# A change to a kernel

A Trainium2 kernel in Tile for eight cores. Each change is traced through the code before it is run; then its result is given, and at the end why.

## The inputs

From the reference program:

~~~python
D_MODEL = 1024
BATCH = 1
SEQ = 256
DEPTH = 2
N_META = 16
CHUNK = 128
PAD = CHUNK
ROPE_THETA = 10000.0
EPS = 1e-6
LB_FLOOR = 1e-30
RET_HEADS = 4
RET_DK = 128
RET_DV = 256
HG_HEADS = 8
HG_DK = 128
HG_DV = 128
DA_HEADS = 8
DA_DH = 64
DA_DV = 2 * DA_DH
N_BRANCH = 3
BRANCH_WIDTH = 1024
D_FF = 2816
CONV_W = 3
Q_BLOCK = 128
MASK_VALUE = -1e30
RET_QK_W = RET_HEADS * RET_DK
RET_V_W = RET_HEADS * RET_DV
HG_K_W = HG_HEADS * HG_DK
HG_V_W = HG_HEADS * HG_DV
DA_QK_W = DA_HEADS * 2 * DA_DH
DA_V_W = DA_HEADS * DA_DV
IN_SPLITS = (RET_QK_W, RET_QK_W, RET_V_W, RET_V_W, HG_K_W, HG_K_W, HG_V_W, HG_V_W, DA_QK_W, DA_QK_W, DA_V_W, N_BRANCH * D_MODEL)
IN_WIDTH = sum(IN_SPLITS)
F32 = jnp.float32
kernel_name = 'hybrid_retention_hgrn2_diffattn_block'
_drawn_inputs = setup_float32
def setup_float32(seed: int = 0) -> dict:
    key = jax.random.key(0)
    ks = jax.random.split(key, 16)
    def nrm(k, shape, scale):
        return jax.random.normal(k, shape, F32) * scale
    return {
        'x': nrm(ks[0], (BATCH, SEQ, D_MODEL), 1.0),
        'meta': nrm(ks[1], (N_META, D_MODEL), 1.0),
        'norm_mix_g': 1.0 + nrm(ks[2], (DEPTH, D_MODEL), 0.02),
        'w_in': nrm(ks[3], (DEPTH, D_MODEL, IN_WIDTH), D_MODEL ** -0.5),
        'w_branch': nrm(ks[4], (DEPTH, N_BRANCH, BRANCH_WIDTH, D_MODEL), BRANCH_WIDTH ** -0.5),
        'w_out': nrm(ks[5], (DEPTH, D_MODEL, D_MODEL), D_MODEL ** -0.5),
        'hg_lb': nrm(ks[6], (DEPTH, HG_K_W), 0.1),
        'da_lambda': nrm(ks[7], (DEPTH, 4, DA_DH), 0.1),
        'da_subln_g': 1.0 + nrm(ks[8], (DEPTH, DA_DV), 0.02),
        'norm_ffn_g': 1.0 + nrm(ks[9], (DEPTH, D_MODEL), 0.02),
        'w_ffn_in': nrm(ks[10], (DEPTH, D_MODEL, 2 * D_FF), D_MODEL ** -0.5),
        'ffn_conv_w': nrm(ks[11], (DEPTH, CONV_W, 2 * D_FF), CONV_W ** -0.5),
        'ffn_conv_b': nrm(ks[12], (DEPTH, 2 * D_FF), 0.01),
        'w_ffn_out': nrm(ks[13], (DEPTH, D_FF, D_MODEL), D_FF ** -0.5),
        'norm_final_g': 1.0 + nrm(ks[14], (D_MODEL,), 0.02),
    }
def setup_float32(seed=0):
    import zlib
    import numpy as np
    out = dict(_drawn_inputs(seed))
    spreads = {}
    factors = {'da_subln_g': 4.753,
     'norm_ffn_g': 2.723,
     'ffn_conv_b': 5.683,
     'norm_final_g': 8.311,
     'hg_lb': 8.0}
    for name, (base, spread) in spreads.items():
        noise = np.random.default_rng([zlib.crc32(name.encode()), seed]).standard_normal(out[name].shape)
        drawn = base * np.exp(spread * noise) if base else spread * noise
        out[name] = __import__('jax').numpy.asarray(drawn.astype(out[name].dtype))
    for name, factor in factors.items():
        out[name] = (out[name] * factor).astype(out[name].dtype)
    return out
def setup_inputs():
    return {k: jnp.asarray(v).astype(jnp.bfloat16) for k, v in setup_float32(0).items()}
~~~

## The kernel

This version passes the check below. Parts that the changes do not touch are left out, as marked.

~~~python
import contextlib
import math
import numpy as np
import concourse.bass as bass
from concourse import mybir
T = 272
T0 = 14
DEPTH = 4
TOL = 150
BIAS = {"hg": 0, "da": 1500, "re": 3000, "rqk": 0}
NM = 16
TILES = [(0, 128), (128, 128), (256, 16)]
LEV = [1, 2, 4, 8, 16, 32, 64, 128, 256]
AX = ("core_a", "core_b", "hbm")
BF = mybir.dt.bfloat16
F32 = mybir.dt.float32
AF = mybir.ActivationFunctionType
OP = mybir.AluOpType
AXL = mybir.AxisListType
def input_shard_spec():
    return {
        "w_branch": (None, None, None, AX),
        "w_out": (None, None, AX),
        "w_ffn_out": (None, None, AX),
        "hg_lb": (None, AX),
    }
def _constants():
# ... lines 28 to 30 left out
    def rope(d):
        inv = 10000.0 ** (-np.arange(0, d, 2, dtype=np.float64) / d)
        ang = inv[:, None] * t[None, :]
        c, s = np.cos(ang), np.sin(ang)
        n = 128 // d
        return (
            np.concatenate([c, c] * n, 0),
            np.concatenate([s, s] * n, 0),
        )
    c1, s1 = rope(128)
    c2, s2 = rope(64)
# ... lines 42 to 50 left out
    hm = np.tile(m, (4, 1, 1)).astype(bf)
# ... lines 52 to 54 left out
        c0 = 0
# ... lines 56 to 64 left out
    def __init__(self, rec, kind, shape, dt, name):
        self.rec, self.kind, self.shape, self.dt, self.name = rec, kind, shape, dt, name
        self.real = None
        self.log = []
        self.uses = 0
        self.slot = None
    def __getitem__(self, idx):
        return View(self, (("idx", idx),), _box(self.shape, idx))
class View:
    def __init__(self, buf, chain, box):
        self.buf, self.chain, self.box = buf, chain, box
    def __getitem__(self, idx):
        return View(self.buf, self.chain + (("idx", idx),), self.box)
    def _m(self, name, *a, **k):
        return View(self.buf, self.chain + ((name, a, k),), self.box)
    def rearrange(self, *a, **k):
        return self._m("rearrange", *a, **k)
    def unsqueeze(self, *a, **k):
        return self._m("unsqueeze", *a, **k)
    def broadcast_to(self, *a, **k):
        return self._m("broadcast_to", *a, **k)
    def real(self):
        x = self.buf.real
        for c in self.chain:
            x = x[c[1]] if c[0] == "idx" else getattr(x, c[0])(*c[1], **c[2])
        return x
# ... lines 91 to 103 left out
def _hit(a, b):
    return all(x[0] < y[1] and y[0] < x[1] for x, y in zip(a, b))
def _res(x):
    return x.real() if isinstance(x, View) else x
class Dyn(View):
    def __init__(self, base, fn):
        super().__init__(base.buf, base.chain, base.box)
        self.fn = fn
    def real(self):
        return self.fn()
def _tile(a, kw):
    up = lambda n: 32 if n <= 32 else 64 if n <= 64 else 128
    k = kw.get("rhs", a[1] if len(a) > 1 else None)
    size = lambda v: v.box[0][1] - v.box[0][0]
    return (up(size(k)), up(size(a[0])))
class Op:
    __slots__ = ("alts", "preds", "succs", "bufs", "prio", "fin", "n", "lat", "bias", "dma", "pre", "pace", "send", "post", "tile")
LAT = {("PE", "S"): 197, ("PE", "V"): 197, ("S", "S"): 143, ("S", "V"): 142, ("V", "V"): 127, ("V", "S"): 128,
       ("S", "G"): 170, ("V", "G"): 155, ("PE", "PE"): 0}
WR = ("out", "accum_out")
class Rec:
    def __init__(self, engines, cap, filler):
        self.eng, self.cap, self.filler = engines, cap, filler
        self.ops, self.group = [], None
        self.slots = {}
    def buf(self, kind, shape, dt, name):
        return Buf(self, kind, list(shape), dt, name)
    def op(self, alts, reads, writes, lat=130, bias=0):
        o = Op()
        o.dma, o.pre, o.pace, o.send, o.tile = 0, 0, False, False, None
        o.alts, o.preds, o.succs, o.bufs, o.n, o.lat, o.bias = alts, set(), [], set(), len(self.ops), lat, bias
# ... lines 135 to 149 left out
        return o
    def dma_op(self, eng, run, reads, writes, cost, bias, issue=420, pre=650, post=1000, paced=False):
        o = self.op([(eng, issue, run)], reads, writes, lat=pre + cost + post, bias=bias)
        o.post = post
        o.dma, o.pre, o.pace = cost, pre, paced
        return o
    def _split(self, a, kw):
        r, w = [], []
        for i, x in enumerate(a):
            (w if i == 0 else r).append(x)
        for k, x in kw.items():
            (w if k in WR else r).append(x)
        return r, w
# ... lines 163 to 175 left out
    def _issue(self, nme, meth, a, kw):
        e = self.eng[nme]
        a2 = [_res(x) for x in a]
        k2 = {k: _res(v) for k, v in kw.items()}
        if meth == "copy":
            if nme == "S":
                return e.activation(k2["out"], k2["in_"], AF.Copy)
            return e.tensor_copy(**k2)
        if meth == "square":
            if nme == "S":
                return e.activation(k2["out"], k2["in_"], AF.Square)
            return e.tensor_tensor(out=k2["out"], in0=k2["in_"], in1=k2["in_"], op=OP.mult)
        return getattr(e, meth)(*a2, **k2)
    def begin(self):
        self.group = []
    def end(self):
        g, self.group = self.group, None
        r, w, c = [], [], 0
        for spec, meth, a, kw, cost in g:
            r1, w1 = self._split(a, kw)
            r += r1
            w += w1
            c += cost
        def run():
            for spec, meth, a, kw, cost in g:
                i = self._issue(spec, meth, a, kw)
            return i
        o = self.op([(g[0][0], c, run)], r, w)
        l = [_tile(x[2], x[3]) for x in g]
        o.tile = (l[0], l[-1], sum(x != y for x, y in zip(l, l[1:])))
    def plan(self, quiet=()):
# ... lines 207 to 219 left out
        dma, end = 0.0, 0.0
# ... lines 221 to 226 left out
        def rate(t):
            k = int((t + 1774) // 3413)
            if cols.get(k - 1, 0) < 3060:
                return 0.833
            return 0.513 if cols.get(k - 2, 0) >= 3060 else 0.42
        def spend(t, c):
            k = int((t + 1774) // 3413)
            cols[k] = cols.get(k, 0) + c
# ... lines 235 to 336 left out
    def emit(self, plan, alloc, pace):
        pools = {k: [alloc(k, i) for i in range(n)] for k, n in self.cap.items()}
        last = {}
        for o, e, fn, nf, slots, after in plan:
            for b, i in slots:
                t = pools[b.kind][i]
                b.real = t[b.dt] if isinstance(t, dict) else t
            if nf:
                self.filler(nf)
            inst = fn()
            last[o] = inst
            for a in after:
                if last.get(a) is not None:
                    pace(inst, last[a])
def kernel(tc, ins, outs):
# ... lines 352 to 361 left out
    with contextlib.ExitStack() as es:
# ... lines 363 to 370 left out
        NPS, NTF, NTB = 7, 12, 13
        fil = pp.tile([128, 512], F32, name="fil")
        fil_src = cp.tile([128, T], BF, name="fil_src")
        def filler(n):
            for _ in range(n):
                nc.tensor.matmul(fil[:, 0:128], lhsT=fil_src[:, 0:128], rhs=fil_src[:, 0:128], start=True, stop=True)
        R = Rec({"PE": nc.tensor, "V": nc.vector, "S": nc.scalar, "G": nc.gpsimd, "SY": nc.sync},
                {"ps": NPS, "tf": NTF, "tb": NTB}, filler)
        def alloc(kind, i):
            if kind == "ps":
                t = pp.tile([128, 512], F32, name=f"ps{i}")
                return {F32: t, BF: t[:].bitcast(BF)}
            return cp.tile([128, T], F32 if kind == "tf" else BF, name=f"{kind}{i}")
        def D(shape, dt, name):
            b = R.buf(None, shape, dt, name)
            b.real = cp.tile(list(shape), dt, name=name)
            return b
        def tf():
            return R.buf("tf", (128, T), F32, "tf")
        def tb():
            return R.buf("tb", (128, T), BF, "tb")
        def ps(dt=F32):
            return R.buf("ps", (128, 512 if dt == F32 else 1024), dt, "ps")
        def tt(out, a, b, op, n=T, fast=False, eng="V"):
            c = (70 + (0.52 if fast else 1.04) * n, 90 + 2.1 * n)
            R(eng, "tensor_tensor", out=out, in0=a, in1=b, op=op, cost=tuple(c[0] if x == "V" else c[1] for x in eng.split("|")))
        def ts(out, a, s1, op0, s2=None, op1=None, n=T, eng="V"):
            ap_ = isinstance(s1, View)
            cv = 70 + 60 * ap_ + (1.04 if a.buf.kind == "ps" else 0.52 if a.buf.dt == F32 else 0.26) * n
            kw = dict(out=out, in0=a, scalar1=s1, scalar2=s2, op0=op0)
            if op1 is not None:
                kw["op1"] = op1
            R(eng, "tensor_scalar", cost=tuple(cv if x == "V" else 120 + 2.7 * n for x in eng.split("|")), **kw)
        def stt(out, a, s, b, op0, op1, n=T):
            R("V", "scalar_tensor_tensor", out=out, in0=a, scalar=s, in1=b, op0=op0, op1=op1, cost=80 + 1.04 * n)
        def act(out, a, f, n=T, **kw):
            c = (52 if a.buf.kind == "ps" else 93) + 0.833 * n + sum(93 if isinstance(v, View) else 0 for v in kw.values())
            R("S", "activation", out, a, f, cost=c, **kw)
        def copy(out, a, n=T, eng="V|S"):
            R(eng, "copy", out=out, in_=a, cost=tuple(70 + 1.04 * n if x == "V" else 52 + 0.833 * n for x in eng.split("|")))
        def mm(out, lhsT, rhs, start, stop, n=T, least=26, **kw):
            R("PE", "matmul", out, lhsT=lhsT, rhs=rhs, start=start, stop=stop, skip_group_check=True,
              cost=0.5 * max(n, least), **kw)
        def tr(out, a, idn, n=128):
            R("PE", "transpose", out, a, idn, cost=0.5 * max(n, 16))
        def memset(x, v, eng="V", n=T):
            R(eng, "memset", x, v, cost=60 + 0.5 * n)
        def dma(out, src, cost=1500, eng="SY", bias=0, paced=False, after=None):
            def run():
                return R.eng[eng].dma_start(out=_res(out), in_=_res(src() if callable(src) else src))
            R.dma_op(eng, run, [src, after], [out], cost, bias, issue=1000 if eng == "G" else 420, paced=paced)
# ... lines 422 to 425 left out
        mats = D((128, 4, 128), BF, "mats")
        sm = D((8, 128), BF, "sm")
        cs = D((128, 4, T), BF, "cs")
        hm = D((128, 6, 32), BF, "hm")
# ... lines 430 to 434 left out
        ident, causal = mats[:, 0, :], mats[:, 3, :]
# ... lines 436 to 450 left out
        def load_pid():
            nonlocal pid
            pid = nc.sync.partition_id()
# ... lines 454 to 459 left out
        def aselect(out, src, op, fill):
            R("G", "affine_select", out=out, in_=src, pattern=[[-1, 128]], compare_op=op, fill=fill, base=0, channel_multiplier=1,
              cost=240)
            R.ops[-1].bias = 60000 if op == OP.is_equal else 30000
# ... lines 464 to 481 left out
        W = [dict(wbuf) for _ in range(2)]
# ... lines 483 to 486 left out
        def load_win(l):
            wi = ins["w_in"][l]
            def piece(dst, off):
                for a in ((0, 8),) if l == 0 else ((0, 4), (4, 8)):
                    dma(dst[:, a[0]:a[1]], lambda a=a: wi[128 * a[0]:128 * a[1], bass.ds(off(), 128)].rearrange("(k p) n -> p k n", p=128),
                        182 * (a[1] - a[0]), paced=l == 1)
            base = {"hgf": 4096, "hgq": 3072, "daq": 7168, "dak": 8192, "hgg": 6144, "reg": 2048,
                    "mg0": 10240, "mg1": 11264, "mg2": 12288}
            for nm in ("hgf", "hgq", "daq", "dak"):
                piece(W[l][nm][:], lambda b=base[nm]: pid * 128 + b)
            wv = W[l]["v"]
            piece(wv[:, :, 0:128], lambda: pid * 128 + 5120)
            piece(wv[:, :, 128:256], lambda: pid * 128 + 9216)
            piece(wv[:, :, 256:384], lambda: pid * 128 + 1024)
            piece(W[l]["rqk"][:], lambda: (pid % 2) * 512 + (pid // 2) * 128)
            for nm in ("hgg", "reg", "mg0", "mg1", "mg2"):
                piece(W[l][nm][:], lambda b=base[nm]: pid * 128 + b)
        def load_rest(l):
            for n in (1, 2, 0):
                dma(W[l]["b"][:, n], ins["w_branch"][l, n].rearrange("(p k) n -> p k n", k=8), 800, paced=True)
            dma(W[l]["o"][:, :], ins["w_out"][l].rearrange("(p k) n -> p k n", k=8), 800, paced=True)
            src = ins["w_ffn_out"][l].rearrange("(r c) n -> c r n", c=352)
            for i, n in ((0, 128), (1, 128), (2, 96)):
                for a in ((0, 4), (4, 8)):
                    dma(W[l]["2"][0:n, i, a[0]:a[1]], src[128 * i:128 * i + n, a[0]:a[1]], 182 * (a[1] - a[0]) * n // 128, paced=True)
        def load_wf(l):
            for h in range(2):
                for a in (0, 4):
                    dma(W[l]["f"][:, h, a:a + 4], lambda h=h, a=a: ins["w_ffn_in"][l, 128 * a:128 * a + 512, bass.ds(pid * 352 + 2816 * h, 352)].rearrange(
                        "(k p) n -> p k n", p=128), 1100, paced=True)
        load_win(0)
        dma(cs[:], cs_d[:, :, :], 850)
        dma(hm[:], hm_d[:, :, :], 270)
        dma(lamt[:].rearrange("p l a d -> p (l a d)"), ins["da_lambda"][:, :, :].flatten().rearrange("(p f) -> p f", p=1), 10, "G")
        dma(dec[:], lambda: dec_d[bass.ds(pid // 2, 1)].rearrange("a p q -> (a p) q"), 400)
# ... lines 522 to 524 left out
        for h in range(2):
            dma(cvr[h * 6:h * 6 + 6, 0:352],
                lambda h=h: ins["ffn_conv_w"][:, :, bass.ds(pid * 352 + 2816 * h, 352)].rearrange("l j n -> (l j) n"), 50)
            dma(cvr[12 + h * 2:14 + h * 2, 0:352], lambda h=h: ins["ffn_conv_b"][:, bass.ds(pid * 352 + 2816 * h, 352)], 50)
        load_rest(0)
        load_wf(0)
        ones_f = D((128, T), F32, "ones_f")
        memset(ones_f[:], 1.0)
        epsb = D((128, 1), F32, "epsb")
        memset(epsb[:], 1e-6)
        vt = [D((128, 384), BF, f"vt{j}") for j in range(3)]
        ret_at = D((128, 432), BF, "ret_at")
        wt = D((128, 432), BF, "wt")
        hD = D((128, 3, 128), BF, "hD")
        hO = D((128, 160), BF, "hO")
        q0, q1 = D((128, T), BF, "q0"), D((128, T), BF, "q1")
        q2 = D((128, 48), BF, "q2")
        ub = [D((128, 2 + T), BF, f"u{i}") for i in range(6)]
        for tl in (vt[2], ret_at, wt, hD, q0, q1, q2):
            memset(tl[:], 0.0, "G", 512)
        for u in ub:
            memset(u[:, 0:2], 0.0, "G", 2)
        smT = D((128, 8), F32, "smT")
        p = ps(BF)
        tr(p[:, 0:8], sm[:, :], mats[0:8, 0, 0:8], 8)
        R.ops[-1].bias = 50000
        copy(smT[:], p[:, 0:8], 8)
        D_Hg = D((128, 8, T), BF, "Hg")
        D_r, D_r2, D_rc = D((128, T), F32, "rstd"), D((128, T), F32, "rstd2"), D((128, 2), F32, "rcol")
        F = D((128, 9, T), BF, "F")
        rs = D((128, 2, 2), F32, "rs")
        sk = [F[:, 4 * i:4 * i + 4].rearrange("p a b -> p (a b)") for i in range(3 - 1)] + [F[:, 8]]
        mk = D((128, 16), F32, "mk")
        rq = D((128, 1), F32, "rq")
        R("V", "tensor_reduce", out=mk[:], in_=ident.rearrange("p (t a) -> p t a", a=8), axis=AXL.X, op=OP.add, cost=210)
        for i, xt in enumerate((x0, x1)):
            act(sk[i][:, 0:1024], xt[:], AF.Square, 1024, accum_out=rs[:, i, 0:1])
        act(sk[2][:, 0:128], xq[:], AF.Square, 128, accum_out=rq[:])
        for xt, (o, n) in zip((x0, x1, x2), TILES):
            for hf in range(2):
                p = ps(BF)
                R.begin()
                for k in range(4):
                    kk = 4 * hf + k
                    tr(p[:, 128 * k:128 * k + n], xt[0:n, 128 * kk:128 * kk + 128], mats[0:n, 0, 0:n], n)
                R.end()
                if o == 128 and hf == 1:
                    for k in range(4):
                        act(D_Hg[:, 4 + k, o:o + n], p[:, 128 * k:128 * k + n], AF.Copy, n, scale=smT[:, 4 + k:5 + k])
                    continue
                tt(D_Hg[:, 4 * hf:4 * hf + 4, o:o + n], p[:, 0:512].rearrange("p (k t) -> p k t", k=4)[:, :, 0:n],
                   smT[:, 4 * hf:4 * hf + 4].unsqueeze(2).broadcast_to([128, 4, n]), OP.mult, 4 * n)
        act(rs[:, :, 1], rs[:, :, 0], AF.Ln, 2, scale=1.0 / 1024, bias=epsb[:])
        act(D_rc[:], rs[:, :, 1], AF.Exp, 2, scale=-0.5)
        pr, dr = ps(), tf()
        for j in range(2):
            act(dr[:, 128 * j:128 * j + 128], ident, AF.Copy, 128, scale=D_rc[:, j:j + 1])
        R.begin()
        for j in range(2):
            mm(pr[:, 128 * j:128 * j + 128], ones_f[:, 0:128], dr[:, 128 * j:128 * j + 128], True, True, 512)
        R.end()
        copy(D_r[:, 0:256], pr[:, 0:256], 256)
        pr2, dr2 = ps(), tf()
        ts(dr2[:, 0:16], mk[:], rq[:], OP.mult, n=16)
        mm(pr2[:, 0:16], ones_f[:, 0:128], dr2[:, 0:16], True, True, 100)
        act(dr2[:, 16:32], pr2[:, 0:16], AF.Ln, 16, scale=1.0 / 1024, bias=epsb[:])
        act(D_r[:, 256:272], dr2[:, 16:32], AF.Exp, 16, scale=-0.5)
        p = ps(BF)
        R.begin()
        for xt, (o, n) in zip((x0, x1, x2), TILES):
            tr(p[:, o:o + n], Dyn(xt[0:n, :], lambda xt=xt, n=n: xt.real[0:n, :].rearrange("p (k d) -> p k d", k=8)[:, bass.ds(po_reg, 1), :].rearrange(
                "p a d -> p (a d)")), mats[0:n, 0, 0:n], n)
        R.end()
        copy(hown[:], p[:, 0:T])
        smT2 = D((128, 16), F32, "smT2")
        p = ps(BF)
        tr(p[:, 0:16], sm2[:, :], mats[0:16, 0, 0:16])
        copy(smT2[:], p[:, 0:16], 16)
        cz, sel2 = D((48, 16), F32, "cz"), D((48, 16), F32, "sel2")
        memset(cz[:], 0.0, "V", 16)
        memset(sel2[:], 0.0, "V", 16)
        for a in (0, 32):
            copy(cz[a:a + 16, :], mats[a:a + 16, 3, a:a + 16], 16, "V")
            copy(sel2[a:a + 16, :], mats[a:a + 16, 0, a:a + 16], 16, "V")
        lbc = D((128, 2, 3), F32, "lbc")
        for i, v in enumerate((1e-30, 1.0, -1.0)):
            memset(lbc[:, 0, i:i + 1], v, "V", 1)
        lt = D((128, 4), F32, "lt")
        tt(lt[:, 0:1], smT2[:, 1:2], smT2[:, 0:1], OP.subtract, 1)
        ts(lt[:, 0:1], lt[:, 0:1], -43.0, OP.max, n=1)
        act(lt[:, 1:2], lt[:, 0:1], AF.Exp, 1, scale=-1.0)
        ts(lt[:, 1:2], lt[:, 1:2], 1.0, OP.add, n=1)
        R("V", "reciprocal", out=lt[:, 2:3], in_=lt[:, 1:2], cost=70)
        ts(lbc[:, 1, 0:1], lt[:, 2:3], 1e-30, OP.max, n=1)
        ts(lbc[:, 1, 1:2], lt[:, 2:3], -1.0, OP.mult, 1.0, OP.add, n=1)
        ts(lbc[:, 1, 2:3], lt[:, 2:3], 1.0, OP.mult, -1.0, OP.add, n=1)
        lami = [0.8 - 0.6 * math.exp(-0.3 * l) for l in range(2)]
        lp = D((1, 2, 2, 64), F32, "lp")
        tt(lp[:], lamt[:, :, 0:4:2, :], lamt[:, :, 1:4:2, :], OP.mult, 256)
        ls, nl1 = D((1, 4), F32, "ls"), D((1, 2), F32, "nl1")
        R("V", "tensor_reduce", out=ls[:], in_=lp[:].rearrange("p a b c -> p (a b) c"), axis=AXL.X, op=OP.add, cost=340)
        act(ls[:], ls[:], AF.Exp, 4)
        nlam, sub = D((128, 2), F32, "nlam"), D((128, 2), F32, "sub")
        for l in range(2):
            stt(nl1[:, l:l + 1], ls[:, 2 * l + 1:2 * l + 2], -lami[l], ls[:, 2 * l:2 * l + 1], OP.add, OP.subtract, 1)
            ts(sub[:, l:l + 1], smT2[:, 2 + l:3 + l], 1.0 - lami[l], OP.mult, n=1)
        p = ps()
        mm(p[:, 0:2], ones_f[0:1, 0:128], nl1[:], True, True, 100)
        copy(nlam[:], p[:, 0:2], 2, "V")
        cvT = D((128, 3, 16), F32, "cvT")
        p = ps(BF)
        R.begin()
        for i in range(3):
            tr(p[:, 16 * i:16 * i + 16], cvr[:, 128 * i:128 * i + 128], mats[0:16, 0, 0:16], 16)
        R.end()
        copy(cvT[:].rearrange("p a b -> p (a b)"), p[:, 0:48], 48)
        dg = [D((128, 6, 3, 128), BF, f"dg{l}") for l in range(2)]
        def build_diag(l):
            for h in range(2):
                for i in range(3):
                    for j in range(3):
                        c = h * 6 + l * 3 + j
                        ts(dg[l][:, h * 3 + i, j, :], ident, cvT[:, i, c:c + 1], OP.mult, n=128, eng="V|G")
        coll = es.enter_context(tc.collective(replica_groups=groups, shared_outs=shared, sems=26))
        sem_it = iter(coll.sems)
        def bcast(dst, src, pat="R p f -> S p R f", cost=1547, bias=0, crit=True, **sizes):
            def run():
                sem = next(sem_it)
                inc = coll.remote_dma_broadcast_einops(_res(dst), _res(src), remote_sem=sem, repeat=pat,
                                                       sizes=sizes or None)
                coll.wait_inc(sem, inc, acquire=[_res(dst)])
            R.dma_op("G", run, [src], [dst], cost, bias, issue=60, pre=300, post=200).send = crit
        PERM = "R (a b) f -> S (R a) b f"
        def send_row(src, dst, c0=0):
            q_, pss = tb(), ps()
            tn = T - c0
            act(q_[:, c0:], src[:, c0:T], AF.Square, tn)
            mm(pss[0:1, c0:T], ones_bf[:, 0:1], q_[:, c0:], True, True, tn)
            row = rows[row_it[0] % 2]
            row_it[0] += 1
            copy(row[:, c0:], pss[0:1, c0:T], tn)
            bcast(dst[:, c0:], row[:, c0:], "R p f -> S (R p) f", 60, crit=dst is not Gs)
        def gather_ln(G_, lhs, width, c0=0):
            pr, ln = ps(), tf()
            mm(pr[:, c0:T], lhs, G_[:, c0:], True, True, T - c0)
            act(ln[:, c0:], pr[:, c0:T], AF.Ln, T - c0, scale=1.0 / width, bias=epsb[:])
            return ln
        def rcol(r):
            pc = ps()
            R.begin()
            for j, (o, n) in enumerate(TILES[:2]):
                mm(pc[0:n, j:j + 1], r[0:1, o:o + n], ones_f[0:1, 0:1], True, True, 100)
            R.end()
            copy(D_rc[:, 0:2], pc[:, 0:2], 2)
            return D_rc
        def proj(w, H, c0=0):
            p = ps()
            for hf in range(2):
                R.begin()
                for k in range(4 * hf, 4 * hf + 4):
                    mm(p[:, c0:T], w[:, k, :], H[:, k, c0:], k == 0, k == 7, T - c0)
                R.end()
            return p
        def nlsig(x, c0=0):
            e, L = tf(), tf()
            act(e[:, c0:], x[:, c0:T], AF.Exp, T - c0, scale=-1.0)
            act(L[:, c0:], e[:, c0:], AF.Ln, T - c0, bias=1.0)
            return L
        kf, hq = D((128, T), BF, "kf"), D((128, T), BF, "hq")
        csr = D((128, 4, T), BF, "csr")
        kd = D((128, T), BF, "kd")
        D_sq = F
        pm_, pc_ = D((128, 2, 6, 32), F32, "pm_"), D((128, 2, 32), F32, "pc_")
        pm2 = D((16, 5, 16), F32, "pm2")
        o_hg, o_da, o_re = (D((128, T), BF, f"o{i}") for i in range(3))
        P = [D((128, 2, 256), BF, f"P{j}") for j in range(2)]
        dgm = [D((128, 2, 128), BF, f"dgm{j}") for j in range(2)]
        sml = [[D((128, 2), F32, f"sml{j}{i}") for i in range(3)] for j in range(2)]
        s2, P2, dg2 = D((48, T), F32, "s2"), D((48, T), BF, "P2"), D((48, 16), BF, "dg2")
        nm2, sl2, ri2 = (D((48, 1), F32, f"s2{i}") for i in range(3))
        qkx = D((128, T), BF, "qkx")
        rows = [D((1, T), BF, f"row{i}") for i in range(2)]
        row_it = [0]
        sgb = [D((128, T), BF, f"mg{n}_s") for n in range(3)]
        yb, h1b, h1, h2b, h2 = D((128, T), BF, "yb"), D((128, T), BF, "h1b"), D((128, T), F32, "h1"), D((128, T), BF, "h2b"), D((128, T), F32, "h2")
        ab = [D((128, T), BF, f"a{i}") for i in range(3)]
        hg_ = D((128, T), F32, "hg_")
        hft = D((128, 2, 130), BF, "hft")
        hlo = D((128, T), BF, "hlo")
        wcol = [0, 272, 416]
        for l in range(2):
            w = W[l]
            c0 = T0 * l
            tn = T - c0
            xs = int(1547 * tn / T)
            if l == 0:
                Hg, r, rc = D_Hg, D_r, D_rc
            else:
                Hg, r = Gh, D_r
                act(r[:], gather_ln(Gq2, ones_bf[0:8, :], 1024)[:], AF.Exp, scale=-0.5)
                rc = rcol(r)
            p = proj(w["hgf"], Hg)
            fl = tf()
            tt(fl[:], p[:, :T], r[:], OP.mult)
            ts(fl[:], fl[:], -43.0, OP.max)
            L = nlsig(fl[:])
            sig, lf, cb = tf(), tf(), tf()
            act(sig[:], L[:], AF.Exp, scale=-1.0)
            act(lf[:], sig[:], AF.Ln, scale=lbc[:, l, 1:2], bias=lbc[:, l, 0:1])
            ts(kf[:], sig[:], lbc[:, l, 2:3], OP.mult, lbc[:, l, 1:2], OP.add)
            R("V", "tensor_tensor_scan", out=cb[:], data0=ones_f[:], data1=lf[:], initial=0.0, op0=OP.mult, op1=OP.add, cost=620)
            p = proj(w["hgq"], Hg)
            tt(hq[:], p[:, :T], r[:], OP.mult)
            for i in (2, 3, 0, 1):
                tt(csr[:, i], cs[:, i], r[:], OP.mult, eng="V|G")
            def roped(wname, pm, ti, outs_):
                p = proj(w[wname], Hg)
                qb = tb()
                copy(qb[:], p[:, :T])
                p2 = ps()
                mm(p2[:, :T], mats[:, pm, :], qb[:], True, True)
                t1, t2 = tb(), tb()
                tt(t1[:], qb[:], csr[:, ti], OP.mult, fast=True, eng="V|G")
                tt(t2[:], p2[:, :T], csr[:, ti + 1], OP.mult)
                for dst, lo, hi, a, b in outs_:
                    tt(dst, t1[lo:hi, a:b], t2[lo:hi, a:b], OP.add, n=b - a, fast=True)
            roped("daq", 2, 2, [(q0[0:64, :], 0, 64, 0, T), (q1[64:128, :], 64, 128, 0, T),
                                (q2[0:64, 0:16], 0, 64, 256, T), (q2[64:128, 32:48], 64, 128, 256, T)])
            roped("dak", 2, 2, [(kd[:], 0, 128, 0, T)])
            for j, (o, n) in enumerate(TILES[:2]):
                p = ps()
                for hf in range(4):
                    R.begin()
                    for k in range(2 * hf, 2 * hf + 2):
                        mm(p[0:n, 0:384], Hg[:, k, o:o + n], w["v"][:, k, :], k == 0, k == 7, 384)
                    R.end()
                act(vt[j][0:n, :], p[0:n, 0:384], AF.Copy, 384, scale=rc[0:n, j:j + 1])
            p = ps()
            R.begin()
            for c in range(3):
                for k in range(8):
                    mm(p[:, 16 * c:16 * c + 16], w["v"][:, k, 128 * c:128 * c + 128], Hg[:, k, 256:272], k == 0, k == 7, 16, least=50)
            R.end()
            v2 = tb()
            tt(v2[:, 0:48].rearrange("p (c t) -> p c t", c=3), p[:, 0:48].rearrange("p (c t) -> p c t", c=3),
               r[:, 256:272].unsqueeze(1).broadcast_to([128, 3, 16]), OP.mult, 48)
            p = ps(BF)
            R.begin()
            for c in range(3):
                tr(p[0:16, 128 * c:128 * c + 128], v2[:, 16 * c:16 * c + 16], ident)
            R.end()
            copy(vt[2][0:16, :], p[0:16, 0:384], 384)
            for li, m in enumerate(LEV):
                Dm, E = tf(), tb()
                if m <= 64:
                    nb = T // (2 * m)
                    full = nb * 2 * m
                    def sp(x):
                        return x.rearrange("p (b h m) -> p b h m", h=2, m=m)
                    cv, dv = sp(cb[:, 0:full]), sp(Dm[:, 0:full])
                    mid = cv[:, :, 0, m - 1:m].broadcast_to([128, nb, m])
                    tt(dv[:, :, 1, :], cv[:, :, 1, :], mid, OP.subtract, full // 2, eng="V|G")
                    tt(dv[:, :, 0, :], mid, cv[:, :, 0, :], OP.subtract, full // 2, eng="V|G")
                else:
                    full = min(2 * m, T)
                    ts(Dm[:, m:full], cb[:, m:full], cb[:, m - 1:m], OP.subtract, n=full - m)
                    ts(Dm[:, 0:m], cb[:, 0:m], cb[:, m - 1:m], OP.subtract, -1.0, OP.mult, n=m)
                act(E[:, 0:full], Dm[:, 0:full], AF.Exp, full)
                if m <= 64:
                    ev, fv, kv, qv = sp(E[:, 0:full]), sp(F[:, li, 0:full]), sp(kf[:, 0:full]), sp(hq[:, 0:full])
                    tt(fv[:, :, 0, :], ev[:, :, 0, :], kv[:, :, 0, :], OP.mult, full // 2, m > 1, "V|G")
                    tt(fv[:, :, 1, :], ev[:, :, 1, :], qv[:, :, 1, :], OP.mult, full // 2, m > 1, "V|G")
                else:
                    tt(F[:, li, 0:m], E[:, 0:m], kf[:, 0:m], OP.mult, m, True, "V|G")
                    tt(F[:, li, m:full], E[:, m:full], hq[:, m:full], OP.mult, full - m, True, "V|G")
            pd = ps()
            for v in range(6):
                def pick(a, b):
                    return (kf[:, a:b], hq[:, a:b]) if v == 0 else (F[:, v - 1, a:b], F[:, v - 1, a:b])
                R.begin()
                for j in range(2):
                    for g in range(4):
                        o = 128 * j + 32 * g
                        lt_, rt_ = pick(o, o + 32)
                        c = (j * 6 + v) * 32
                        mm(pd[32 * g:32 * g + 32, c:c + 32], lt_, rt_, True, True, 12, least=12, tile_position=(0, 32 * g))
                if v < 5:
                    lt_, rt_ = pick(256, 272)
                    mm(pd[0:16, 384 + 16 * v:400 + 16 * v], lt_, rt_, True, True, 12, least=12)
                R.end()
            tt(pm_[:], pd[:, 0:384].rearrange("p (j v q) -> p j v q", j=2, v=6),
               hm[:].unsqueeze(1).broadcast_to([128, 2, 6, 32]), OP.mult, 384)
            R("V", "tensor_reduce", out=pc_[:], in_=pm_[:].rearrange("p j v q -> p j q v"), axis=AXL.X, op=OP.add, cost=470)
            for g in range(4):
                copy(hD[32 * g:32 * g + 32, 0:2, 32 * g:32 * g + 32], pc_[32 * g:32 * g + 32], 64)
            tt(pm2[:], pd[0:16, 384:464].rearrange("p (v q) -> p v q", v=5), hm[0:16, 0:5, 0:16], OP.mult, 80)
            R("V", "tensor_reduce", out=hD[0:16, 2, 0:16], in_=pm2[:].rearrange("p v q -> p q v"), axis=AXL.X, op=OP.add, cost=150)
            po = ps()
            R.begin()
            for a in (0, 64, 128, 192):
                b = a % 128
                mm(po[b:b + 32, a + 32:a + 64], F[:, 5, a:a + 32], F[:, 5, a + 32:a + 64], True, True, 32, tile_position=(0, b))
            R.end()
            R.begin()
            for o in (0, 128):
                mm(po[0:64, o + 64:o + 128], F[:, 6, o:o + 64], F[:, 6, o + 64:o + 128], True, True, 64)
            R.end()
            R.begin()
            mm(po[:, 256:384], F[:, 7, 0:128], F[:, 7, 128:256], True, True, 128)
            mm(po[:, 384:400], F[:, 8, 0:128], F[:, 8, 256:272], True, True, 16)
            mm(po[:, 400:416], F[:, 8, 128:256], F[:, 8, 256:272], True, True, 16)
            R.end()
            pov = po[:, 0:256].rearrange("p (j q) -> p j q", j=2)
            copy(hD[0:64, 0:2, 64:128], pov[0:64, :, 64:128], 128)
            copy(hD[0:32, 0:2, 32:64], pov[0:32, :, 32:64], 64)
            copy(hD[64:96, 0:2, 96:128], pov[64:96, :, 96:128], 64)
            copy(hO[:], po[:, 256:416], 160)
            oh = ps()
            R.begin()
            for j, (o, n) in enumerate(TILES):
                mm(oh[:, o:o + n], vt[j][:, 0:128], hD[:, j, 0:n], j == 0, False, n)
            mm(oh[:, 128:272], vt[0][:, 0:128], hO[:, 0:144], False, False, 144)
            mm(oh[:, 256:272], vt[1][:, 0:128], hO[:, 144:160], False, True, 16)
            R.end()
            def sumsq(srcs):
                pss = ps()
                for i, s_ in enumerate(srcs):
                    q_ = tb()
                    act(q_[:], s_, AF.Square)
                    mm(pss[:, :T], ones_bf[:], q_[:], i == 0, i == len(srcs) - 1)
                ln = tf()
                act(ln[:], pss[:, :T], AF.Ln, scale=1.0 / (128 * len(srcs)), bias=epsb[:])
                return ln
            def gate(wname):
                p = proj(w[wname], Hg, c0)
                g_, gc = tb(), tb()
                tt(g_[:, c0:], p[:, c0:T], r[:, c0:], OP.mult, tn)
                ts(gc[:, c0:], g_[:, c0:], -43.0, OP.max, n=tn)
                return g_, nlsig(gc[:], c0)
            def gated(src, ln, gl, dst):
                ln, src, dst = (v[:, c0:T] for v in (ln, src, dst))
                g_, L = gl
                s_ = tb()
                L2 = tf()
                stt(L2[:, c0:T], ln, 0.5, L[:, c0:T], OP.mult, OP.add, tn)
                act(s_[:, c0:T], L2[:, c0:T], AF.Exp, tn, scale=-1.0)
                s3 = tb()
                tt(s3[:, c0:T], s_[:, c0:T], g_[:, c0:T], OP.mult, tn, fast=True)
                tt(dst, src, s3[:, c0:T], OP.mult, tn)
            ghg = gate("hgg")
            lnh = sumsq([oh[:, :T]])
            gated(oh, lnh, ghg, o_hg)
            bcast(Go[1][:, :, c0:], o_hg[:, c0:], PERM, cost=xs, crit=False, bias=BIAS["hg"], b=8)
            pw = ps()
            for j, (o, n) in enumerate(TILES):
                kn = o + n
                p = ps()
                if j < 2:
                    R.begin()
                    for m, qz in enumerate((q0, q1)):
                        mm(p[:, 256 * m:256 * m + kn], qz[:, o:o + n], kd[:, 0:kn], m == 0, False, kn)
                        mm(p[:, 256 * m + o:256 * m + kn], ident, causal, False, m == 1, 128)
                    R.end()
                    sv = p[:].rearrange("p (m k) -> p m k", m=2)[:, :, 0:kn]
                    nmx, sl, ri = sml[j]
                    R("V", "tensor_reduce", out=nmx[:], in_=sv, axis=AXL.X, op=OP.max, negate=True, cost=80 + 2.08 * kn)
                    ts(nmx[:], nmx[:], 0.125, OP.mult, n=2)
                    for m in range(2):
                        act(P[j][:, m, 0:kn], sv[:, m, :], AF.Exp, kn, bias=nmx[:, m:m + 1], scale=0.125, accum_out=sl[:, m:m + 1])
                    R("V", "reciprocal", out=ri[:], in_=sl[:], cost=80)
                    tt(ri[:, 1:2], ri[:, 1:2], nlam[:, l:l + 1], OP.mult, 1)
                    for m in range(2):
                        ts(dgm[j][:, m], ident, ri[:, m:m + 1], OP.mult, n=128)
                    R.begin()
                    for kb in range(j + 1):
                        c = wcol[kb] + o - TILES[kb][0]
                        for m in range(2):
                            mm(pw[:, c:c + 128], P[j][:, m, 128 * kb:128 * kb + 128], dgm[j][:, m], m == 0, m == 1, 128)
                    R.end()
                else:
                    mm(p[0:48, 0:T], q2[:], kd[:], True, True)
                    copy(s2[:, 0:256], p[0:48, 0:256], 256)
                    tt(s2[:, 256:272], p[0:48, 256:272], cz[:], OP.add, 16)
                    R("V", "tensor_reduce", out=nm2[:], in_=s2[:], axis=AXL.X, op=OP.max, negate=True, cost=350)
                    ts(nm2[:], nm2[:], 0.125, OP.mult, n=1)
                    act(P2[:], s2[:], AF.Exp, bias=nm2[:], scale=0.125, accum_out=sl2[:])
                    R("V", "reciprocal", out=ri2[:], in_=sl2[:], cost=80)
                    tt(ri2[32:48], ri2[32:48], nlam[32:48, l:l + 1], OP.mult, 1)
                    ts(dg2[:], sel2[:], ri2[:], OP.mult, n=16)
                    R.begin()
                    for kb, (ko, kn_) in enumerate(TILES):
                        c = wcol[kb] + o - ko
                        mm(pw[0:kn_, c:c + 16], P2[:, ko:ko + kn_], dg2[:], True, True, 16)
                    R.end()
            copy(wt[:, 0:272], pw[:, 0:272])
            copy(wt[:, 272:416], pw[:, 272:416], 144)
            copy(wt[0:16, 416:432], pw[0:16, 416:432], 16)
            def av(vcol, A):
                po_ = ps()
                R.begin()
                for j, (o, n) in enumerate(TILES):
                    mm(po_[:, o:T], vt[j][:, vcol:vcol + 128], A[:, wcol[j]:wcol[j] + T - o], j == 0, j == 2, T - o)
                R.end()
                return po_
            od = av(128, wt)
            lnd = sumsq([od[:, :T]])
            sd = tf()
            act(sd[:], lnd[:], AF.Exp, scale=-0.5)
            stt(o_da[:], od[:, :T], sub[:, l:l + 1], sd[:], OP.mult, OP.mult)
            bcast(Go[2][:, :, c0:], o_da[:, c0:], PERM, cost=xs, crit=False, bias=BIAS["da"], b=8)
            roped("rqk", 1, 0, [(qkx[:], 0, 128, 0, T)])
            bcast(Gr[:], qkx[:], crit=False, bias=BIAS["rqk"])
            psr = ps()
            R.begin()
            for j, (o, n) in enumerate(TILES):
                mm(psr[0:n, wcol[j]:wcol[j] + T - o], Dyn(Gr[:], lambda o=o, n=n: Gr.real[:, bass.ds(pk, 1), o:o + n].rearrange("p a t -> p (a t)")),
                   Dyn(Gr[:], lambda o=o: Gr.real[:, bass.ds(pq, 1), o:T].rearrange("p a t -> p (a t)")), True, True, T - o)
            R.end()
            tt(ret_at[:, 0:416], psr[:, 0:416], dec[:, 0:416], OP.mult, 416)
            tt(ret_at[0:16, 416:432], psr[0:16, 416:432], dec[0:16, 416:432], OP.mult, 16)
            or0 = av(256, ret_at)
            send_row(or0, Gs)
            lnr_ = gather_ln(Gs, sel[:], 256)
            grg = gate("reg")
            gated(or0, lnr_, grg, o_re)
            bcast(Go[0][:, :, c0:], o_re[:, c0:], PERM, cost=xs, crit=False, bias=BIAS["re"], b=8)
            for n in range(3):
                _, L = gate(f"mg{n}")
                act(sgb[n][:, c0:], L[:, c0:], AF.Exp, tn, scale=-1.0)
            if l == 0:
                load_win(1)
                load_rest(1)
            ys = []
            for n in (0, 2, 1):
                p = ps()
                R.begin()
                for k in range(8):
                    mm(p[:, c0:T], w["b"][:, n, k, :], Go[n][:, k, c0:], k == 0, k == 7, tn)
                R.end()
                y_ = tf()
                tt(y_[:, c0:], p[:, c0:T], sgb[n][:, c0:], OP.mult, tn)
                ys.append(y_)
            y2 = tf()
            tt(y2[:, c0:], ys[0][:, c0:], ys[1][:, c0:], OP.add, tn, eng="V|G")
            tt(yb[:, c0:], y2[:, c0:], ys[2][:, c0:], OP.add, tn)
            bcast(Gy[:, :, c0:], yb[:, c0:], PERM, cost=xs, b=8)
            p = ps()
            for hf in range(2):
                R.begin()
                for k in range(4 * hf, 4 * hf + 4):
                    mm(p[:, c0:T], w["o"][:, k, :], Gy[:, k, c0:], k == 0, k == 7, tn)
                R.end()
            hprev = hown if l == 0 else h2
            ts(hg_[:], hprev[:], smT2[:, 4 + l:5 + l], OP.mult)
            stt(h1b[:, c0:], p[:, c0:T], smT2[:, 4 + l:5 + l], hg_[:, c0:], OP.mult, OP.add, tn)
            bcast(Gh1[:, :, c0:], h1b[:, c0:], cost=xs)
            tt(h1[:, c0:], p[:, c0:T], hprev[:, c0:], OP.add, tn)
            send_row(h1, Gq1, c0)
            if l == 0:
# ... lines 984 to 1053 left out
                R("V", "tensor_reduce", out=ss[:, :, 0:1], in_=Gf[:, :, :, 128:129].rearrange("p r j c -> p j c r"), axis=AXL.X,
                  op=OP.add, cost=90)
# ... lines 1056 to 1067 left out
        def pace(inst, after):
            tc.add_manual_dep(inst.ins, after.ins.name,
                              mybir.DependencyInfo(mybir.DependencyClass.Sync, mybir.DependencyReason.DATA), reason="pace")
        plan, end, sends = R.plan()
# ... lines 1072 to 1080 left out
~~~

## The check

Each version is built for the chip and then run in the instruction-level simulator with its race detector on. The run must end, and the outputs must be finite and agree with the reference within bounds. A version can fail by a data race, a semaphore race, a deadlock, NaN or inf, wrong values, a read of memory that it has not written, or a refusal by the build. The simulator fills memory that was never written with NaN and refuses most reads of bytes that still belong to an earlier tile. Tile gives a tile its slot at its first write; tiles of one tag take their slots in the order in which the code first writes them, while other ready work may be reordered; a deadlock over slots is found when the kernel is built. The race detector takes semaphore waits and drains, with what follows from them, as order. Queue order serves between TensorE's matmuls and transposes, except in the row-tile case below; on another engine it does not order a compute instruction's write after an earlier compute instruction's read, whatever the distance. It also counts as data races, when nothing orders them, two engines on one PSUM bank and 32-partition quadrant, reads included; two matmuls from different row tiles of one tiling mode into one bank and quadrant; and two Pool instructions in which different Q7 cores both read or both write the same 16 partitions, the cores being counted from each operand's start partition. A wait on an engine's compute instruction covers its earlier compute instructions. Most reads of SBUF or PSUM bytes last written under another tensor's name are refused, padding included.

## Change 1, to the kernel above

~~~diff
--- before.py
+++ after.py
@@ -537,10 +537,9 @@
         wt = D((128, 432), BF, "wt")
         hD = D((128, 3, 128), BF, "hD")
         hO = D((128, 160), BF, "hO")
-        q0, q1 = D((128, T), BF, "q0"), D((128, T), BF, "q1")
-        q2 = D((128, 48), BF, "q2")
+        qd = D((128, T), BF, "qd")
         ub = [D((128, 2 + T), BF, f"u{i}") for i in range(6)]
-        for tl in (vt[2], ret_at, wt, hD, q0, q1, q2):
+        for tl in (vt[2], ret_at, wt, hD):
             memset(tl[:], 0.0, "G", 512)
         for u in ub:
             memset(u[:, 0:2], 0.0, "G", 2)
@@ -600,11 +599,11 @@
         p = ps(BF)
         tr(p[:, 0:16], sm2[:, :], mats[0:16, 0, 0:16])
         copy(smT2[:], p[:, 0:16], 16)
-        cz, sel2 = D((48, 16), F32, "cz"), D((48, 16), F32, "sel2")
-        memset(cz[:], 0.0, "V", 16)
+        cz, sel2 = D((16, 48), BF, "cz"), D((48, 16), F32, "sel2")
+        memset(cz[:], 0.0, "V", 48)
         memset(sel2[:], 0.0, "V", 16)
         for a in (0, 32):
-            copy(cz[a:a + 16, :], mats[a:a + 16, 3, a:a + 16], 16, "V")
+            copy(cz[:, a:a + 16], mats[0:16, 0, 0:16], 16, "V")
             copy(sel2[a:a + 16, :], mats[a:a + 16, 0, a:a + 16], 16, "V")
         lbc = D((128, 2, 3), F32, "lbc")
         for i, v in enumerate((1e-30, 1.0, -1.0)):
@@ -691,16 +690,16 @@
             act(L[:, c0:], e[:, c0:], AF.Ln, T - c0, bias=1.0)
             return L
         kf, hq = D((128, T), BF, "kf"), D((128, T), BF, "hq")
-        csr = D((128, 4, T), BF, "csr")
         kd = D((128, T), BF, "kd")
         D_sq = F
-        pm_, pc_ = D((128, 2, 6, 32), F32, "pm_"), D((128, 2, 32), F32, "pc_")
-        pm2 = D((16, 5, 16), F32, "pm2")
+        pm_ = D((128, 2, 6, 32), BF, "pm_")
+        pm2 = D((128, 5, 16), BF, "pm2")
+        memset(pm2[:], 0.0, "G", 80)
         o_hg, o_da, o_re = (D((128, T), BF, f"o{i}") for i in range(3))
         P = [D((128, 2, 256), BF, f"P{j}") for j in range(2)]
         dgm = [D((128, 2, 128), BF, f"dgm{j}") for j in range(2)]
         sml = [[D((128, 2), F32, f"sml{j}{i}") for i in range(3)] for j in range(2)]
-        s2, P2, dg2 = D((48, T), F32, "s2"), D((48, T), BF, "P2"), D((48, 16), BF, "dg2")
+        P2, dg2 = D((48, T), BF, "P2"), D((48, 16), BF, "dg2")
         nm2, sl2, ri2 = (D((48, 1), F32, f"s2{i}") for i in range(3))
         qkx = D((128, T), BF, "qkx")
         rows = [D((1, T), BF, f"row{i}") for i in range(2)]
@@ -735,22 +734,19 @@
             R("V", "tensor_tensor_scan", out=cb[:], data0=ones_f[:], data1=lf[:], initial=0.0, op0=OP.mult, op1=OP.add, cost=620)
             p = proj(w["hgq"], Hg)
             tt(hq[:], p[:, :T], r[:], OP.mult)
-            for i in (2, 3, 0, 1):
-                tt(csr[:, i], cs[:, i], r[:], OP.mult, eng="V|G")
-            def roped(wname, pm, ti, outs_):
+            def roped(wname, pm, ti, dst):
                 p = proj(w[wname], Hg)
                 qb = tb()
                 copy(qb[:], p[:, :T])
+                t1, t2 = tb(), tb()
+                tt(t1[:], qb[:], cs[:, ti], OP.mult, fast=True, eng="V|G")
+                tt(t2[:], qb[:], cs[:, ti + 1], OP.mult, fast=True, eng="V|G")
                 p2 = ps()
-                mm(p2[:, :T], mats[:, pm, :], qb[:], True, True)
-                t1, t2 = tb(), tb()
-                tt(t1[:], qb[:], csr[:, ti], OP.mult, fast=True, eng="V|G")
-                tt(t2[:], p2[:, :T], csr[:, ti + 1], OP.mult)
-                for dst, lo, hi, a, b in outs_:
-                    tt(dst, t1[lo:hi, a:b], t2[lo:hi, a:b], OP.add, n=b - a, fast=True)
-            roped("daq", 2, 2, [(q0[0:64, :], 0, 64, 0, T), (q1[64:128, :], 64, 128, 0, T),
-                                (q2[0:64, 0:16], 0, 64, 256, T), (q2[64:128, 32:48], 64, 128, 256, T)])
-            roped("dak", 2, 2, [(kd[:], 0, 128, 0, T)])
+                mm(p2[:, :T], ident, t1[:], True, False)
+                mm(p2[:, :T], mats[:, pm, :], t2[:], False, True)
+                tt(dst, p2[:, :T], r[:], OP.mult)
+            roped("daq", 2, 2, qd[:])
+            roped("dak", 2, 2, kd[:])
             for j, (o, n) in enumerate(TILES[:2]):
                 p = ps()
                 for hf in range(4):
@@ -814,11 +810,18 @@
                 R.end()
             tt(pm_[:], pd[:, 0:384].rearrange("p (j v q) -> p j v q", j=2, v=6),
                hm[:].unsqueeze(1).broadcast_to([128, 2, 6, 32]), OP.mult, 384)
-            R("V", "tensor_reduce", out=pc_[:], in_=pm_[:].rearrange("p j v q -> p j q v"), axis=AXL.X, op=OP.add, cost=470)
+            tt(pm2[0:16], pd[0:16, 384:464].rearrange("p (v q) -> p v q", v=5), hm[0:16, 0:5, 0:16], OP.mult, 80)
+            pz = ps()
+            R.begin()
+            for v in range(6):
+                mm(pz[:, 0:64].rearrange("p (j q) -> p j q", j=2), ident, pm_[:, :, v, :], v == 0, v == 5, 64)
+            for v in range(5):
+                mm(pz[:, 64:80], ident, pm2[:, v, :], v == 0, v == 4, 16)
+            R.end()
+            pzv = pz[:, 0:64].rearrange("p (j q) -> p j q", j=2)
             for g in range(4):
-                copy(hD[32 * g:32 * g + 32, 0:2, 32 * g:32 * g + 32], pc_[32 * g:32 * g + 32], 64)
-            tt(pm2[:], pd[0:16, 384:464].rearrange("p (v q) -> p v q", v=5), hm[0:16, 0:5, 0:16], OP.mult, 80)
-            R("V", "tensor_reduce", out=hD[0:16, 2, 0:16], in_=pm2[:].rearrange("p v q -> p q v"), axis=AXL.X, op=OP.add, cost=150)
+                copy(hD[32 * g:32 * g + 32, 0:2, 32 * g:32 * g + 32], pzv[32 * g:32 * g + 32], 64)
+            copy(hD[0:16, 2, 0:16], pz[0:16, 64:80], 16)
             po = ps()
             R.begin()
             for a in (0, 64, 128, 192):
@@ -859,7 +862,7 @@
                 p = proj(w[wname], Hg, c0)
                 g_, gc = tb(), tb()
                 tt(g_[:, c0:], p[:, c0:T], r[:, c0:], OP.mult, tn)
-                ts(gc[:, c0:], g_[:, c0:], -43.0, OP.max, n=tn)
+                ts(gc[:, c0:], g_[:, c0:], -43.0, OP.max, n=tn, eng="V|G")
                 return g_, nlsig(gc[:], c0)
             def gated(src, ln, gl, dst):
                 ln, src, dst = (v[:, c0:T] for v in (ln, src, dst))
@@ -881,8 +884,12 @@
                 p = ps()
                 if j < 2:
                     R.begin()
-                    for m, qz in enumerate((q0, q1)):
-                        mm(p[:, 256 * m:256 * m + kn], qz[:, o:o + n], kd[:, 0:kn], m == 0, False, kn)
+                    for m in range(2):
+                        mm(p[:, 256 * m:256 * m + kn], qd[64 * m:64 * m + 64, o:o + n], kd[64 * m:64 * m + 64, 0:kn], m == 0, False, kn,
+                           tile_position=(64 * m, 0))
+                    R.end()
+                    R.begin()
+                    for m in range(2):
                         mm(p[:, 256 * m + o:256 * m + kn], ident, causal, False, m == 1, 128)
                     R.end()
                     sv = p[:].rearrange("p (m k) -> p m k", m=2)[:, :, 0:kn]
@@ -902,12 +909,17 @@
                             mm(pw[:, c:c + 128], P[j][:, m, 128 * kb:128 * kb + 128], dgm[j][:, m], m == 0, m == 1, 128)
                     R.end()
                 else:
-                    mm(p[0:48, 0:T], q2[:], kd[:], True, True)
-                    copy(s2[:, 0:256], p[0:48, 0:256], 256)
-                    tt(s2[:, 256:272], p[0:48, 256:272], cz[:], OP.add, 16)
-                    R("V", "tensor_reduce", out=nm2[:], in_=s2[:], axis=AXL.X, op=OP.max, negate=True, cost=350)
+                    mm(p[0:48, 0:T], cz[:], causal[0:16, 0:1].broadcast_to([16, T]), True, False)
+                    mm(p[0:48, 256:272], cz[:], causal[0:16, 0:16], False, False, 16)
+                    R.begin()
+                    for m in range(2):
+                        mm(p[32 * m:32 * m + 16, 0:T], qd[64 * m:64 * m + 64, 256:272], kd[64 * m:64 * m + 64, :], False, m == 1, T,
+                           tile_position=(64 * m, 32 * m))
+                    R.end()
+                    s2 = p[0:48, 0:T]
+                    R("V", "tensor_reduce", out=nm2[:], in_=s2, axis=AXL.X, op=OP.max, negate=True, cost=360)
                     ts(nm2[:], nm2[:], 0.125, OP.mult, n=1)
-                    act(P2[:], s2[:], AF.Exp, bias=nm2[:], scale=0.125, accum_out=sl2[:])
+                    act(P2[:], s2, AF.Exp, bias=nm2[:], scale=0.125, accum_out=sl2[:])
                     R("V", "reciprocal", out=ri2[:], in_=sl2[:], cost=80)
                     tt(ri2[32:48], ri2[32:48], nlam[32:48, l:l + 1], OP.mult, 1)
                     ts(dg2[:], sel2[:], ri2[:], OP.mult, n=16)
@@ -932,7 +944,7 @@
             act(sd[:], lnd[:], AF.Exp, scale=-0.5)
             stt(o_da[:], od[:, :T], sub[:, l:l + 1], sd[:], OP.mult, OP.mult)
             bcast(Go[2][:, :, c0:], o_da[:, c0:], PERM, cost=xs, crit=False, bias=BIAS["da"], b=8)
-            roped("rqk", 1, 0, [(qkx[:], 0, 128, 0, T)])
+            roped("rqk", 1, 0, qkx[:])
             bcast(Gr[:], qkx[:], crit=False, bias=BIAS["rqk"])
             psr = ps()
             R.begin()
~~~

### Trace

1. The hunks in order.
   - Setup: `q0`, `q1`, `q2` and their memsets give way to `qd` (128,T) BF.
   - `cz` becomes (16,48) BF, zeroed and filled with two 16x16 identities from `mats`.
   - `csr`, `pc_` and `s2` go. `pm_` and `pm2` become BF, and `pm2` has 128 rows with a Pool memset.
   - `roped` multiplies by `cs` before the rotation, sums two products in PSUM tile `p2`, and scales by `r` on the way out.
   - The hgrn diagonal sums move from `tensor_reduce` to eleven identity matmuls into `pz`.
   - `gc` in `gate` may run on Pool.
   - The `j < 2` scores use 64-row halves of `qd` and `kd` with `tile_position=(64 * m, 0)`.
   - The `j == 2` scores add the mask through `cz`, then use positions `(64 * m, 32 * m)`.
   - The `rqk` call takes the new signature.

2. Initial writes.
   - `qd` is written whole by `tt(dst, p2[:, :T], r[:], OP.mult)` before its reads, so dropping the zeroing leaves no unwritten byte.
   - `wt`, `hD`, `ret_at` and `vt[2]` keep their memsets.
   - `cz[:]` is zeroed whole. Columns 0:16 and 32:48 then take `mats[0:16, 0, 0:16]`, and columns 16:32 stay zero.
   - `sel2` is unchanged, and its partition starts are 0 and 32.
   - `pm2` is zeroed on all 128 rows. `tt(pm2[0:16], ...)` rewrites only rows 0 to 15, so rows 16 to 127 give finite zeros to the identity matmul in both layers.

3. `roped`. The old result is (q·r)·cos plus the rotation of q, times r·sin. The new one is r·(q·cos + rot(q·sin)).
   - Does multiplying by sin before rotating change the value? The printed `rope` builds `[s, s] * n`, so both rows of a rotated pair carry the same sine if the matrix swaps halves. The matrix itself is in left-out lines of the kernel. The half layout printed for sine is the one such a rotation needs, so the value holds up to rounding.
   - `r` is a per-column factor and commutes with both row products.
   - `p2` receives `start=True`, then `start=False`, with K=128 both times. That is one full-height tile, so queue order serves.
   - Operands for the Pool alternative are `qb`, `cs` and `t1`/`t2`, all in SBUF and all starting at partition 0. The final product reads PSUM on the default engine V, which is legal.

4. `pz`.
   - The first six matmuls cover columns 0:64, with the start flag at v=0. The next five cover 64:80, with the start flag at v=0.
   - Does the second start flag damage the first sum? The Trainium skill's PSUM page says such a flag clears status bits over the bank, not data. By then the first sum is finished, and nothing is added to it again.
   - `pm_[:, :, v, :]` is [128,2,32] and the output is viewed as j by q, also [128,2,32].
   - The copies to `hD` read `pzv[32g:32g+32]` and `pz[0:16, 64:80]`. Source and destination start partitions agree, and the values go through fp32 PSUM.
   - BF products bring rounding only. No low-precision accumulation output is declared.

5. `gate`: `gc` and `g_` are both tb tiles in SBUF, so Pool may take the max with an immediate. Nothing touches PSUM.

6. The `j == 2` block, o=256, n=16.
   - The first matmul has lhsT `cz` [16,48] and rhs a column broadcast to [16,272]. It writes `causal[q,0]` into rows 0:16 and 32:48, and zero in rows 16:32. Column 0 is visible to every query, so the old code's reading of `causal` gives 0 there.
   - The second adds `causal[0:16,0:16]` at columns 256:272. The start flag covered two quadrants (48 rounds to 64) and the first matmul set bits on all 272 columns, so both later additions accumulate.
   - Products m=0 and m=1 come from row tiles 0 and 64 with a 64x32 shape. Do they meet in one quadrant? Outputs are `p[0:16]` and `p[32:48]`, quadrants 0 and 1, so they do not.
   - The `cz` matmuls have K=16 and M=48, a different tile shape from 64x32, so the rule on one tiling mode does not pair them.
   - Rows 16:32 hold zeros from `cz`. `P2` is therefore finite there, and `sel2` is zero on those rows.

7. The `j < 2` block, j=0: o=0, n=128, kn=128.
   - m=0: `p[:, 0:128]`, lhsT `qd[0:64, 0:128]`, rhs `kd[0:64, 0:128]`, position (0,0), start set.
   - m=1: `p[:, 256:384]`, lhsT `qd[64:128, 0:128]`, rhs `kd[64:128, 0:128]`, position (64,0), start clear.
   - The tile shape is 64 rows by 128 columns in both, so there is one tiling mode and two row tiles.
   - `p` is `pp.tile([128, 512], F32)`: 512 x 4 = 2048 bytes per partition, exactly one bank. Both outputs span partitions 0 to 127, so all four quadrants of that bank are shared.
   - The old code used `qz[:, o:o + n]` with K=128 and zeroed halves. Every matmul covered all rows, and no two row tiles existed.

8. Is anything between those two matmuls an ordering?
   - `R.begin()`/`R.end()` fold them into one op whose `run` calls `self._issue` back to back. The group is not a paced DMA op, so `emit` adds no `pace` wait between its members.
   - The columns 0:128 and 256:384 do not overlap, and both are on PE, so the remaining order is the queue.
   - The Trainium skill's PSUM page states that two TensorE writes from different row tiles of one tiling mode into one bank and quadrant raise the collision error, or give silently wrong sums at one or two columns. Software must order them.
   - The check counts the same pair as a data race and says queue order does not serve across row tiles.

9. Other trips.
   - j=1: o=128, kn=256, outputs `p[:, 0:256]` and `p[:, 256:512]` of one bank, again rows 0 and 64. The pair repeats in both layers, four pairs in all.
   - The added `R.end()`/`R.begin()` separates the `ident`/`causal` matmuls. Those are K=128, another mode, and come after both products, so the split does not part m=0 from m=1.
   - Accumulation flags hold: the start at m=0 clears the bank's bits, m=1 overwrites on clear bits, and the mask adds. The arithmetic is right. The fault is the concurrency.

10. Could the build stop it earlier? Position (64,0) matches operands starting at partition 64 and an output starting at 0, with K=64, so each instruction is legal alone. Step 2 leaves no unwritten read, and the SBUF buffers shrink on balance.

11. Weighing. Steps 3 to 6 leave only rounding. Steps 7 to 9 leave a pair of matmuls that meets the row-tile rule on every schedule, since both sit in one group and one bank. The forecast is a data race reported at the first diff-attention score block.

Verdict before the run: it fails with a data race (chance of passing: 4 in 100).

### Result

The version failed with a data race.

~~~text
concourse.bass_interp.WorkerRaceCondition: Worker process crashed during simulation: 1 (exit code 1), 2 (exit code 1), 3 (exit code 1), 4 (exit code 1), 5 (exit code 1), 6 (exit code 1), 7 (exit code 1), 8 (exit code 1)
Worker 1 raised bass_rust.PsumBankConflict: PSUM bank conflict (core 0): PE WRITE(ps2_239) and the earlier PE WRITE(ps2_239) both use PSUM bank 3, partitions 0-31, and nothing orders them: the earlier instruction is PE instruction #228 and engine PE is only synchronized with PE instructions through #194. PSUM collision: two Tensor Engine matmuls from different row tiles (stationary operands at SBUF partitions 0 and 64, tiling mode 64x128) write the same PSUM bank quadrant (partitions 0-127 and 0-127) without ordering. The PE array runs different row tiles of one tiling mode concurrently; on tr [cut]
Prior Instruction I-506 :  PE Matmult wait:S[DVE_88]>=46 out=[dt.float32@ps2_239_set:[[512, 128], [1, 256]]] in=[dt.bfloat16@kd_196_set:[[272, 64], [1, 256]], dt.bfloat16@qd_162_set+128:[[272, 64], [1, 128]]] start_tensor_calc=True stop_tensor_calc=False tile_size=(64, 128) tile_position=(0, 0) ldweights=False  layer=timed_kernel
Current Instruction I-507 :  PE Matmult out=[dt.float32@ps2_239_set+256:[[512, 128], [1, 256]]] in=[dt.bfloat16@kd_196_set+17408:[[272, 64], [1, 256]], dt.bfloat16@qd_162_set+17536:[[272, 64], [1, 128]]] start_tensor_calc=False stop_tensor_calc=False tile_size=(64, 128) tile_position=(64, 0) ldweights=False  layer=timed_kernel
Prior Instruction Traceback:
File "kernel.py", line 1091, in kernel
R.emit(plan, alloc, pace)
File "kernel.py", line 346, in emit
inst = fn()
File "kernel.py", line 201, in run
i = self._issue(spec, meth, a, kw)
File "kernel.py", line 188, in _issu
~~~

## Trying a fix

Steps 7 to 9 found this. I-506 and I-507 are m=0 and m=1 at j=1: row tiles 0 and 64, tiling mode 64x128, both writing ps2_239 in bank 3. A repair needs separate banks, so each map gets its own PSUM tile, its own start flag and its own maximum.

~~~diff
--- before.py
+++ after.py
@@ -884,19 +884,16 @@
                 p = ps()
                 if j < 2:
-                    R.begin()
+                    pm12 = (p, ps())
                     for m in range(2):
-                        mm(p[:, 256 * m:256 * m + kn], qd[64 * m:64 * m + 64, o:o + n], kd[64 * m:64 * m + 64, 0:kn], m == 0, False, kn,
+                        mm(pm12[m][:, 0:kn], qd[64 * m:64 * m + 64, o:o + n], kd[64 * m:64 * m + 64, 0:kn], True, False, kn,
                            tile_position=(64 * m, 0))
-                    R.end()
-                    R.begin()
                     for m in range(2):
-                        mm(p[:, 256 * m + o:256 * m + kn], ident, causal, False, m == 1, 128)
-                    R.end()
-                    sv = p[:].rearrange("p (m k) -> p m k", m=2)[:, :, 0:kn]
+                        mm(pm12[m][:, o:kn], ident, causal, False, True, 128)
                     nmx, sl, ri = sml[j]
-                    R("V", "tensor_reduce", out=nmx[:], in_=sv, axis=AXL.X, op=OP.max, negate=True, cost=80 + 2.08 * kn)
-                    ts(nmx[:], nmx[:], 0.125, OP.mult, n=2)
                     for m in range(2):
-                        act(P[j][:, m, 0:kn], sv[:, m, :], AF.Exp, kn, bias=nmx[:, m:m + 1], scale=0.125, accum_out=sl[:, m:m + 1])
+                        R("V", "tensor_reduce", out=nmx[:, m:m + 1], in_=pm12[m][:, 0:kn], axis=AXL.X, op=OP.max, negate=True,
+                          cost=80 + 1.04 * kn)
+                        ts(nmx[:, m:m + 1], nmx[:, m:m + 1], 0.125, OP.mult, n=1)
+                        act(P[j][:, m, 0:kn], pm12[m][:, 0:kn], AF.Exp, kn, bias=nmx[:, m:m + 1], scale=0.125, accum_out=sl[:, m:m + 1])
                     R("V", "reciprocal", out=ri[:], in_=sl[:], cost=80)
                     tt(ri[:, 1:2], ri[:, 1:2], nlam[:, l:l + 1], OP.mult, 1)
~~~

Row tiles 0 and 64 now write different PSUM tiles, and a reused slot is parted by the reads of its last user. No operation needs both tiles, so the seven slots should suffice, though the left-out planner could object. The j == 2 pair stays in quadrants 0 and 1. The mask matmuls use another tiling mode on the same bank, which queue order should serve. Values behind the first fault, rounded through BF in roped and pm_, are untested. A pass is likelier than not. Chance of passing: 77 in 100.

The patched version passed the check.

The passing run confirms the cure: no unordered pair from different row tiles is left in one bank and quadrant, and the `j == 2` block passed unchanged. It was not run on a chip. "A repair needs separate banks" is too strong: full 128-row operands in one bank would also do. Each map already had its own maximum. The patch gives up the pair's common group and uses a second PSUM tile.

## Why change 1 failed

The rule is in the Trainium skill's PSUM page: two matmuls from different row tiles of one tiling mode may not write one bank and quadrant unordered. Before the change, the zeroed parts of `q0`, `q1` and `q2` let every score matmul span all 128 rows, so there was one row tile and queue order served.

A chip would be harmed: the PSUM page measured error 1004 for such writes at four or more columns per matmul.

The trace in hindsight. Steps 7 and 8 decided it, and their account holds.

Step 11's "reported at the first diff-attention score block" is false in the order of the code: the printed outputs are 256 columns wide, which is kn for j=1; j=0 would give 128. Which block is issued first is up to the planner, whose lines are left out.

The counts in steps 7 and 9 hold: 2048 bytes, and two pairs in each of two layers make four. Step 3's equality of sine within a rotated pair rested on a matrix built in left-out lines; the patched version keeps that `roped` and passes the check, as it does with `pz` of step 4. Step 6 holds too: the patched version keeps its `j == 2` block, with row tiles 0 and 64 in different quadrants and the `cz` matmuls in another tiling mode. Step 9's view of the mask matmuls also stands, since each still follows a 64-row product into the same bank.

To carry over. When zero-padded 128-row matmul operands are cut into row halves with `tile_position`, check whether the halves write the same PSUM bank and quadrant with only queue order between them, because TensorE queue order does not serve across row tiles of one tiling mode.
